# A change to a kernel

A Trainium2 kernel in raw Bass. Each change is traced through the code before it is run; then its result is given, and at the end why.

## The inputs

From the reference program:

~~~python
D_MODEL = 1024
BATCH = 1
SEQ = 1024
DEPTH = 1
DEC_BATCH = 1
DEC_SEQ = 64
PAST_LEN = 512
CHUNK = 64
D_MIX = D_MODEL
D_CONV = D_MIX // 4
D_ATT = D_MIX // 2
D_SC = D_MIX - D_CONV - D_ATT
N_HEADS_B = 8
HEAD_DIM_B = D_ATT // N_HEADS_B
CONV_A_WIDTH = 31
CONV_C_WIDTH = 3
BAND_CHUNKS = 8
BAND_PAST = BAND_CHUNKS * CHUNK
REL_CLIP = 128
N_REL = 2 * REL_CLIP + 1
N_MEM = 256
N_HEADS_X = 4
HEAD_DIM_X = D_MODEL // N_HEADS_X
D_FF = 4 * D_MODEL
EPS = 1e-6
NEG = -1e30
IN_COLS = 2 * D_CONV + 3 * D_ATT + 3 * D_SC
SPLITS = (D_CONV, 2 * D_CONV, 2 * D_CONV + D_ATT, 2 * D_CONV + 2 * D_ATT, 2 * D_CONV + 3 * D_ATT,
          2 * D_CONV + 3 * D_ATT + D_SC, 2 * D_CONV + 3 * D_ATT + 2 * D_SC)
kernel_name = 'hybrid_streaming_encoder_step'
~~~

The reference program's inputs, by name, type and shape:

~~~text
x_prompt: float32 [1, 1024, 1024]
x_sample: float32 [1, 64, 1024]
cache_conv_a: float32 [1, 1, 30, 256]
cache_band_k: float32 [1, 1, 512, 8, 64]
cache_band_v: float32 [1, 1, 512, 8, 64]
cache_conv_c: float32 [1, 1, 2, 256]
cache_mem_k: float32 [1, 1, 256, 4, 256]
cache_mem_v: float32 [1, 1, 256, 4, 256]
mem_prompt: float32 [1, 256, 1024]
norm_mix: float32 [1, 1024]
w_in: float32 [1, 1024, 2816]
conv_a_w: float32 [1, 31, 256]
conv_a_b: float32 [1, 256]
ln_a_g: float32 [1, 256]
ln_a_b: float32 [1, 256]
q_norm: float32 [1, 64]
k_norm: float32 [1, 64]
rel_bias: float32 [1, 8, 257]
conv_c_w: float32 [1, 3, 256]
out_norm: float32 [1, 1024]
w_out: float32 [1, 1024, 1024]
norm_x: float32 [1, 1024]
norm_mem: float32 [1, 1024]
w_xq: float32 [1, 1024, 1024]
w_xk: float32 [1, 1024, 1024]
w_xv: float32 [1, 1024, 1024]
xq_norm: float32 [1, 256]
xk_norm: float32 [1, 256]
w_xo: float32 [1, 1024, 1024]
norm_ff: float32 [1, 1024]
w_up: float32 [1, 1024, 4096]
w_down: float32 [1, 4096, 1024]
~~~

## The kernel

This version passes the check below. Parts that the changes do not touch are left out, as marked.

~~~python
from contextlib import ExitStack
import numpy as np
import concourse.bass as bass
from concourse import mybir
F32 = mybir.dt.float32
F32R = mybir.dt.float32r
ACT = mybir.ActivationFunctionType
ALU = mybir.AluOpType
AX = mybir.AxisListType
P = 128
D = 1024
KT = D // P
SEQ, DEC = 1024, 64
NCH = 3
CH = 364
T = NCH * CH
TOK = SEQ + DEC
NMEM = 256
CA = 30
CC = 2
# ... lines 21 to 23 left out
BC = [(0, 384, (0, 1, 2)), (384, 768, (3, 4, 5)), (768, T, (6, 7, 8))]
# ... lines 25 to 32 left out
S_MEM, S_IN, S_OUT, S_XQ, S_XO, S_UP = 0, 16, 38, 46, 54, 62
# ... lines 34 to 37 left out
class Semaphores:
    def __init__(self, sem):
# ... lines 40 to 49 left out
        self.tile_done = sem("tile_done")
        self.tile_read = sem("tile_read")
        self.stat_done = sem("stat_done")
# ... lines 53 to 55 left out
        self.bc_used = sem("bc_used")
# ... lines 57 to 71 left out
        self.mem_stored = sem("mem_stored")
# ... lines 73 to 125 left out
        self.xs_sq = sem("xs_sq")
        self.xs_sum = sem("xs_sum")
        self.xkv_in0 = sem("xkv_in0")
        self.xkv_in1 = sem("xkv_in1")
        self.xkv_hi = sem("xkv_hi")
        self.xkv_lo = sem("xkv_lo")
        self.xq_hi = sem("xq_hi")
        self.xq_lo = sem("xq_lo")
# ... lines 134 to 141 left out
        self.x_pv = sem("x_pv")
        self.x_ohi = sem("x_ohi")
        self.x_olo = sem("x_olo")
        self.o_pad = sem("o_pad")
# ... lines 146 to 152 left out
        self.Q, self.K, self.V, self.KC, self.VC = Q, K, V, KC, VC
class CrossOperands:
    def __init__(self, Q, KV):
        self.Q, self.KV = Q, KV
def build(nc, xT, memT, slabs, par, rbrev, ctxa, ctxc, kcT, vc, mkcT, mvc,
          o_y, o_ca, o_cc, o_k, o_v, o_kc, o_vc, o_mk, o_mv):
    ctx = ExitStack()
    with ctx:
        base = (nc.sbuf_base + 31) // 32 * 32
        TB = 4 * T
        A0, B0, Y0, W0 = base, base + 16 * TB, base + 32 * TB, base + 40 * TB
        R0 = W0 + 3 * 8192
        def at(name, shape, dt, off):
            return nc.alloc_sbuf_tensor_at(name, shape, dt, offset=off, align_bytes=16)
# ... lines 167 to 170 left out
        Y = at("Y", [P, KT * T], F32, Y0)
        RAW = at("w_raw", [P, 2, D], F32, W0)
# ... lines 173 to 196 left out
        MX = [at("mem_hi", [P, 8 * NMEM], F32R, B0 + 8192), at("mem_lo", [P, 8 * NMEM], F32R, B0 + 16384)]
        MSQ = at("mem_sq", [P, 8, NMEM], F32, B0 + 24576)
        KV = at("mem_kv", [P, 16, NMEM], F32, B0 + 32768)
        VMN = at("mem_v", [P, 2, D], F32, B0 + 49152)
        MSUM = at("mem_sum", [P, NMEM], F32, B0 + 57344)
        RM = at("mem_rstd", [P, NMEM], F32, B0 + 60416)
        def slot(name, i, dt=F32):
            return at(name, [P, T], dt, B0 + i * TB)
        UEW = CA + SEQ + CA + DEC
        UE = at("ua_ext", [P, 2, UEW], F32, B0)
        CAW = UEW - CA
        CAV = at("conv_acc", [P, 2, CAW], F32, B0 + 9216)
        QKV = [slot(f"q_raw{j}", 12 + j) for j in range(4)] + [slot(f"k_raw{j}", 8 + j) for j in range(4)] \
# ... lines 210 to 212 left out
        AT = []
        for r in range(2):
            o = A0 + 8 * r * TB
            AT.append(BandOperands(
                Q=[at(f"q_hi{r}", [P, T], F32R, o), at(f"q_lo{r}", [P, T], F32R, o + TB)],
                K=[at(f"k_hi{r}", [P, T], F32R, o + 2 * TB), at(f"k_lo{r}", [P, T], F32R, o + 3 * TB)],
                V=[at(f"v_hi{r}", [P, 9, P], F32R, o + 4 * TB), at(f"v_lo{r}", [P, 9, P], F32R, o + 4 * TB + 4608)],
                KC=[at(f"kc_hi{r}", [P, 512], F32R, o + 4 * TB + 9216),
                    at(f"kc_lo{r}", [P, 512], F32R, o + 4 * TB + 11264)],
                VC=[at(f"vc_hi{r}", [P, 4, P], F32R, o + 4 * TB + 13312),
                    at(f"vc_lo{r}", [P, 4, P], F32R, o + 4 * TB + 15360)]))
        SS = [at(f"scores{r}", [P, 2, 640], F32, B0 + 5120 * r) for r in range(2)]
        BIAS = [at("bias0", [P, 2, 640], F32, B0 + 10240), at("bias1", [P, 2, 640], F32, W0 + 18432)]
        PT = [[at(f"pt_{n}{r}", [P, 4, 256], F32R, W0 + 4096 * (2 * r + x)) for x, n in enumerate(("hi", "lo"))]
              for r in range(2)]
        PT5 = [[at("pt5_hi0", [P, 256], F32R, W0 + 16384), at("pt5_lo0", [P, 256], F32R, W0 + 17408)],
               [at("pt5_hi1", [P, 256], F32R, W0 + 23552), at("pt5_lo1", [P, 256], F32R, B0 + 15360)]]
# ... lines 230 to 232 left out
        BX = at("bias_ext", [8, 768], F32, B0 + 5 * TB)
        ext_d = nc.dram_tensor("bias_ext_d", [8, 768], F32, kind="Internal").ap()
        rep_d = nc.dram_tensor("bias_rep_d", [P, 8 * 768], F32, kind="Internal").ap()
        y1_d = nc.dram_tensor("y1_d", [KT, P, T], F32, kind="Internal").ap()
        OS = [at(f"o_sq{i}", [P, T], F32, A0 + i * TB) for i in range(2)]
# ... lines 238 to 251 stand in the diff
        def y(i):
            return Y[:, i * T:(i + 1) * T]
        Y4, Y5 = y(4), y(5)
        PS = ctx.enter_context(nc.psum_tensor("ps", [P, 8, 512], F32))
        s = Semaphores(sem)
        w_in = [s.w_in0, s.w_in1]
        xkv_in = [s.xkv_in0, s.xkv_in1]
# ... lines 259 to 262 left out
        def chunks(ap):
            return ap.rearrange("p (c n) -> p c n", n=CH)
        def act_split(e, sl, par, tile_needed):
            e.wait_ge(w_in[par], 16 * ((sl // 2) + 1) if isinstance(sl, int) else sl * 8 + 16 - 8 * par)
            e.wait_ge(s.tile_done, tile_needed)
            e.activation(WH[:, par], RAW[:, par], ACT.Copy).then_inc(s.w_hi, 1)
        def dve_split(e, sl, par):
            e.wait_ge(s.w_hi, sl + 1)
            e.tensor_tensor(WL[:, par], RAW[:, par], WH[:, par].bitcast(F32), ALU.subtract).then_inc(s.w_lo, 1)
        def act_split2(e, sl, par):
            e.wait_ge(w_in[par], 8 * (sl - par) + 16)
            e.activation(W2[0][:, par], RAW2[:, par], ACT.Copy).then_inc(s.w_hi, 1)
# ... lines 275 to 277 left out
        def pe_part(e, par, wpar, X, ks, W=None, k0=0, woff=0, first=True, last=True, kwait=None):
            wh, wl = W or (WH, WL)
            for n, k in enumerate(ks):
                if kwait is not None:
                    kwait(k)
                w = slice(woff + k * P, woff + (k + 1) * P)
                for m, (wt, xt) in enumerate(((wh, X[0]), (wh, X[1]), (wl, X[0]))):
# ... lines 285 to 288 left out
            if last:
                ins.then_inc(s.tile_done, 1)
        def pe_tile(e, par, wpar, X, nk=KT, **more):
            pe_part(e, par, wpar, X, range(nk), **more)
        class Count:
            def __init__(self):
                self.stat = 0
# ... lines 296 to 298 left out
            def used(self, n):
                return n - self.other
        def pe_stat(e, cnt, pairs, rhs, bc_seen):
            if cnt.stat:
                e.wait_ge(s.stat_read, cnt.stat)
            if bc_seen:
                e.wait_ge(s.bc_used, bc_seen)
            for b, t0 in enumerate(BLK):
                for n, src in enumerate(pairs):
                    ins = e.matmul(PS[:, 6, 2 * b:2 * b + 2], src[:, t0:t0 + P], rhs[:, :],
# ... lines 309 to 318 stand in the diff
                if c == 1:
                    e.wait_ge(s.stat_read, cnt.stat)
                if c == 2:
                    used(n - 1)
                bank = 6 if c == 1 else 7
                for b in blocks:
                    ins = e.transpose(PS[:, bank, BLK[b] - lo:BLK[b] - lo + P], src(b), ID[:, :])
                ins.then_inc(s.bc_done, 1)
                cnt.bc += 1
        def act_bcast(e, cnt, dst):
            for c, (lo, hi, blocks) in enumerate(BC):
                bank = 6 if c == 1 else 7
                e.wait_ge(s.bc_done, cnt.bc + 1)
                e.activation(dst[:, lo:hi], PS[:, bank, 0:hi - lo], ACT.Copy).then_inc(s.bc_used, 1)
                cnt.bc += 1
        def act_root(e, cnt, dim):
            e.wait_ge(s.stat_done, cnt.stat + 1)
            if cnt.rc:
                e.wait_ge(s.rc_done, cnt.rc)
            e.activation(CRT[:, :], PS[:, 6, 0:18:2], ACT.Sqrt, bias=EPSC[:, :], scale=1.0 / dim)\
                .then_inc(s.stat_read, 1)
            cnt.stat += 1
            cnt.rc += 1
        def dve_recip(e, cnt):
            e.wait_ge(s.stat_read, cnt.stat + 1)
            if cnt.bc:
                e.wait_ge(s.bc_done, cnt.bc)
            e.reciprocal(CRC[:, :], CRT[:, :]).then_inc(s.rc_done, 1)
            cnt.stat += 1
            cnt.rc += 1
# ... lines 349 to 388 left out
        def _(sp):
            for par in range(2):
                sp.dma_start(RAW[:, par], slabs[par]).then_inc(w_in[par], 16)
            def load(i, buf):
                for par in range(2):
                    sp.wait_ge(s.w_lo, i * 2 + par - 1)
                    sp.dma_start(buf[:, par], slabs[bass.ds(i * 2 + par, 1)].rearrange("o p c -> p (o c)"))\
                        .then_inc(w_in[par], 16)
            with sp.Fori(1, S_OUT // 2) as i:
                load(i, RAW)
            sp.wait_ge(s.pv_done, 27)
# ... lines 400 to 418 stand in the diff
                load(i, RAW)
        @block.gpsimd
        def _(g):
            g.dma_start(MR[:, :, :], memT.rearrange("k p n -> p k n")).then_inc(s.mem_in, 16)
            g.dma_start(PAR[:, :], par).then_inc(s.params_in, 16)
            for k in range(KT):
# ... lines 425 to 427 left out
                if k == 0:
# ... lines 429 to 434 left out
                    for n, (ap, value) in enumerate((
# ... lines 436 to 440 left out
            g.dma_start(o_mk.rearrange("k p n -> p k n"), KV[:, 0:8]).then_inc(s.mem_stored, 16)
            g.wait_ge(s.mv_cp, 4)
            g.dma_start(o_mv.rearrange("a p n -> p a n"), VMN[:, :, :]).then_inc(s.mem_stored, 16)
            g.wait_ge(s.stat_done, 3)
# ... lines 445 to 453 left out
            g.tensor_scalar(BX[:, :], BX[:, :], -1.0, 0.0, ALU.mult, ALU.add).then_inc(s.bx_done, 1)
# ... lines 455 to 468 left out
            def load_bias(j):
                if j >= 2:
                    g.wait_ge(s.ttr_done, 18 * (j - 1))
                else:
                    g.wait_ge(s.gn_done, 4)
                    g.wait_ge(s.w_lo, S_OUT)
                    g.wait_ge(s.tile_done, S_OUT)
# ... lines 476 to 483 left out
            def load_cache(j):
                if j == 0:
                    g.wait_ge(s.gn_done, 4)
                    g.wait_ge(s.stat_done, 14)
# ... lines 488 to 491 left out
            g.wait_ge(s.tile_read, S_IN + 22)
# ... lines 493 to 505 left out
            for k in range(KT):
                g.wait_ge(s.tile_read, S_OUT + k + 1)
# ... lines 508 to 510 left out
            g.wait_ge(s.xq_lo, 4)
# ... lines 512 to 516 left out
            for m in range(KT):
                g.wait_ge(s.tile_read, td(N_G - 1) + m + 1)
# ... lines 519 to 523 left out
        def _(e):
            cnt = Count()
            for par in range(2):
                e.wait_ge(w_in[par], 16)
                e.activation(WH[:, par], RAW[:, par], ACT.Copy).then_inc(s.w_hi, 1)
# ... lines 529 to 533 left out
            e.activation(MSQ[:, :, :], MR[:, :, :], ACT.Square).then_inc(s.mem_sq, 1)
# ... lines 535 to 540 left out
            e.wait_ge(s.stat_done, 1)
# ... lines 542 to 546 left out
            e.activation(RM[:, :], PS[:, 7, 0:NMEM], ACT.Copy).then_inc(s.bc_used, 1)
# ... lines 548 to 550 left out
            e.activation(TT[:, :], y(0), ACT.Square).then_inc(s.sq_done, 1)
            with e.Fori(1, 8) as i:
# ... lines 553 to 556 left out
                e.activation(TT[:, :], Y[:, bass.ds(i * T, T)], ACT.Square).then_inc(s.sq_done, 1)
            e.wait_ge(s.tile_read, 8)
            e.activation(MSQ[:, :, :], KV[:, 0:8], ACT.Square).then_inc(s.kq_sq, 1)
# ... lines 560 to 565 left out
            e.wait_ge(s.stat_done, cnt.stat + 1)
# ... lines 567 to 570 left out
            def sigmoid(i):
                e.wait_ge(s.tile_read, S_IN + 2 + 2 * i)
# ... lines 573 to 581 left out
            def group_sq(n, tiles, ready, cnt_ready):
                e.wait_ge(ready, cnt_ready)
                e.wait_ge(s.stat_done, cnt.stat)
                e.activation(TT[:, :], tiles[0], ACT.Square).then_inc(s.g_sq, 1)
                e.activation(Y4, tiles[1], ACT.Square).then_inc(s.g_sq, 1)
            for i in range(4, 22):
# ... lines 588 to 594 left out
                if 11 <= i <= 18:
                    j = i - 11
                    e.wait_ge(s.tile_read, S_IN + 10 + j + 1)
                    e.wait_ge(s.stat_done, cnt.stat)
                    e.activation(TT[:, :], QKV[j][:, :], ACT.Square).then_inc(s.qk_sq, 1)
                    e.wait_ge(s.stat_done, cnt.stat + 1)
# ... lines 601 to 603 left out
                if i == 19:
                    e.wait_ge(s.stat_done, cnt.stat + 1)
                    e.activation(CRT[:, :], PS[:, 6, 0:18:2], ACT.Copy, scale=1.0 / 256).then_inc(s.stat_read, 1)
# ... lines 607 to 623 left out
            def cache_hi(j):
# ... lines 625 to 628 left out
                e.activation(r.KC[0][:, :], RKC[:, :], ACT.Copy).then_inc(s.kc_hi, 1)
                e.activation(r.VC[0][:, :, :], RVC[:, :, :], ACT.Copy).then_inc(s.kc_hi, 1)
            def q_hi(j):
                e.wait_ge(s.q_nrm, 3 * j + 3)
                e.activation(AT[j % 2].Q[0][:, :], QKV[j][:, :], ACT.Copy).then_inc(s.qk2_hi, 1)
            def k_hi(j):
                e.wait_ge(s.k_nrm, 3 * j + 3)
                e.activation(AT[j % 2].K[0][:, :], QKV[4 + j][:, :], ACT.Copy).then_inc(s.qk2_hi, 1)
            def v_hi(j, c):
# ... lines 638 to 641 left out
                e.activation(r.V[0][:, 3 * c:3 * c + nb], PS[:, bank, 0:nb * P].rearrange("p (b n) -> p b n", n=P),
                             ACT.Copy).then_inc(s.v_hi, 1)
                if c == 2:
                    e.activation(r.V[0][0:64, 8], PS[0:64, bank, 256:384], ACT.Copy).then_inc(s.v_hi, 1)
# ... lines 646 to 658 left out
            def exps(n):
                _, cols, _ = keys(n)
# ... lines 661 to 667 left out
            def o_out(n):
                j, b = divmod(n, 9)
                e.wait_ge(s.pv_done, n + 1)
                for h in range(2):
                    rows = slice(64 * h, 64 * h + 64)
                    q0, c0_, w = (P * b, h * P, P) if b < 8 else (SEQ, h * P + 64, 64)
                    e.activation(y(2 + j)[rows, q0:q0 + w], PS[rows, 7, c0_:c0_ + w], ACT.Copy).then_inc(s.o_used, 1)
            def pt_hi(n):
                for p in range(pieces(n)):
# ... lines 677 to 681 left out
                    e.activation(pt_piece(0, n, p), PS[0:rows, 4 + p, 0:w], ACT.Copy).then_inc(s.pt_hi, 1)
            def o_square(i):
# ... lines 684 to 687 left out
                e.activation(OS[min(i, 1)][:, :], y(2 + i), ACT.Square).then_inc(s.o_sq, 1)
            def b_hi(k):
                e.wait_ge(s.kv_out, 128)
                e.wait_ge(s.v_lo, 16)
                e.activation(B[0][:, k * T:(k + 1) * T], y(k), ACT.Copy).then_inc(s.b_hi, 1)
# ... lines 693 to 699 left out
            for n in range(N_U):
# ... lines 701 to 716 left out
                if n in (32, 33):
                    act_split2(e, S_OUT + n - 32, n - 32)
# ... lines 719 to 724 left out
            act_root(e, cnt, 512)
# ... lines 726 to 729 left out
            def residual(t0, i, par, norm, acc0):
                m = i * 2 + par
                e.wait_ge(s.tile_read, m + (t0 + 1))
                e.wait_ge(s.acc_done, m + acc0)
                act_split(e, m + (t0 + 2), par, m + (t0 + 1))
                e.activation(A[0][:, bass.ds(m * T, T)], Y[:, bass.ds(m * T, T)], ACT.Copy,
                             scale=PAR[:, bass.ds(m + _cols[norm], 1)]).then_inc(s.a_hi, 1)
                e.activation(TT[:, :], Y[:, bass.ds(m * T, T)], ACT.Square).then_inc(s.sq_done, 1)
            with e.Fori(0, 4) as i:
                for par in range(2):
                    residual(S_OUT, i, par, "norm_x", 8)
# ... lines 741 to 774 stand in the diff
                    e.wait_ge(s.x_t, u - 1)
                    e.wait_ge(s.x_rec, u - 1)
                for b in range(xblocks(u)):
# ... lines 778 to 783 stand in the diff
                e.wait_ge(s.x_t, 5 * h + (2 * g + 2 if g < 2 else 5))
                if q:
                    e.wait_ge(s.x_pv, q)
                    e.wait_ge(s.x_ptlo, q)
                k = 2 + 2 * (q % 2)
                e.activation(XPT[0][:, :, 0:w], PS[:, k:k + 2, 0:w], ACT.Copy).then_inc(s.x_pthi, 1)
            def xo_hi(q):
                h, g = divmod(q, 3)
                e.wait_ge(s.x_pv, q + 1)
                for d in range(2):
# ... lines 794 to 801 stand in the diff
                q, last = xgroup(u)
                if last:
                    xpt_hi(q)
                if u + 2 < N_XU:
                    xexp(u + 2)
# ... lines 807 to 815 stand in the diff
            xo_hi(done)
            cnt.bc += 12
            with e.Fori(0, 4) as i:
                for par in range(2):
                    residual(S_XO, i, par, "norm_ff", 16)
            def hidden(t, h0, j, slot):
                e.wait_ge(s.tile_read, t + (j + 1))
                e.activation(HID[:, :], HID[:, :], ACT.Square).then_inc(s.h_sq, 1)
                e.wait_ge(s.h_sq, h0 + (j + 1))
                e.activation(B[0][:, (slot + j) * T:(slot + j + 1) * T], HID[:, :], ACT.Copy).then_inc(s.h_hi, 1)
            def mlp_group(g, half):
                if not isinstance(g, int) or g < N_G - 1:
                    for j in range(4):
                        act_split(e, su(g) + (j + 2), j % 2, tu(g) + (j + 1))
                        hidden(tu(g), g * 4 + 4, j, 4 * (1 - half))
                for j in range(4 if not isinstance(g, int) or g < N_G - 1 else 2):
                    act_split(e, sd(g) + (j + 2), j % 2, td(g) + (2 * j + 2))
            act_root(e, cnt, D)
            act_bcast(e, cnt, RSTD)
            for j in range(4):
                act_split(e, S_UP + j + 2, j % 2, S_UP + j + 1)
                hidden(S_UP, 0, j, 0)
            with e.Fori(0, 3) as i:
# ... lines 839 to 843 left out
        def _(e):
            cnt = Count()
            dve_split(e, 0, 0)
            dve_split(e, 1, 1)
# ... lines 848 to 854 left out
            e.tensor_reduce(MSUM[:, :], MSQ[:, :, :].rearrange("p k n -> p n k"), AX.X, ALU.add).then_inc(s.mem_sum, 1)
# ... lines 856 to 861 left out
            def add_sq(n):
                e.wait_ge(s.sq_done, n + 1)
                e.tensor_tensor(ACC[:, :], ACC[:, :], TT[:, :], ALU.add).then_inc(s.acc_done, 1)
            def mem_evac(t, par):
                e.wait_ge(s.tile_done, t + 1)
                e.tensor_tensor(KV[:, bass.ds(t, 1)].rearrange("p o n -> p (o n)"), PS[:, 3 * par, 0:NMEM],
                                RM[:, :], ALU.mult).then_inc(s.tile_read, 1)
# ... lines 869 to 872 left out
            e.wait_ge(s.bc_used, 1)
# ... lines 874 to 891 left out
            def evac(i, dst):
                e.wait_ge(s.tile_done, S_IN + i + 1)
                e.wait_ge(s.bc_used, 4)
                e.tensor_tensor(chunks(dst), ps_tile(i % 2), chunks(RSTD[:, :]), ALU.mult).then_inc(s.tile_read, 1)
# ... lines 896 to 905 left out
            e.wait_ge(s.stat_read, cnt.stat + 1)
# ... lines 907 to 911 left out
            e.wait_ge(s.tile_read, S_MEM + 8)
# ... lines 913 to 918 left out
            def glu(i):
                e.wait_ge(s.sig_done, i + 1)
                e.wait_ge(s.tile_read, S_IN + 1 + 2 * i)
                if i == 0:
                    e.wait_ge(s.stat_done, 3)
# ... lines 924 to 959 left out
            def conv_c(i, gate, h3, out):
                for j in range(3):
                    w = par_col("conv_c_w", 2 * j + i)
                    src = y(i)[:, j:j + T - CC]
                    if j == 0:
# ... lines 965 to 967 left out
                        e.tensor_scalar(gate[:, 0:T - CC], src, w, None, ALU.mult).then_inc(s.c3_done, 1)
# ... lines 969 to 972 left out
            def group_sum(n):
                e.wait_ge(s.g_sq, 2 * n + 2)
                e.tensor_tensor(TT[:, :], TT[:, :], Y4, ALU.add).then_inc(s.g_sum, 1)
            for i in range(4, 22):
# ... lines 977 to 981 left out
                elif i in (5, 8):
# ... lines 983 to 985 left out
                    e.wait_ge(s.tile_read, S_IN + i + 1)
# ... lines 987 to 990 left out
                elif i in (6, 9):
# ... lines 992 to 995 left out
                    e.wait_ge(s.tile_read, S_IN + i + 1)
# ... lines 997 to 1000 left out
                else:
                    if i == 10:
                        e.wait_ge(s.mem_stored, 32)
# ... lines 1004 to 1009 left out
                if i == 12:
                    cnt.bc += 3
                    for c in range(2):
                        e.wait_ge(s.bc_used, cnt.bc)
# ... lines 1014 to 1018 left out
                if i == 19:
                    cnt.stat += 1
                    cnt.bc += 3
                    for h in range(2):
                        e.wait_ge(s.bc_used, cnt.bc)
                        e.tensor_tensor(y(h), y(h), BCM[:, :], ALU.subtract).then_inc(s.xa_sub, 1)
                    group_sum(1)
                if i == 20:
                    dve_recip(e, cnt)
                    cnt.bc += 3
                    for h in range(2):
                        e.wait_ge(s.bc_used, cnt.bc)
# ... lines 1031 to 1038 left out
                if i == 21:
                    dve_recip(e, cnt)
                    cnt.bc += 3
                    for h in range(2):
                        e.wait_ge(s.bc_used, cnt.bc)
# ... lines 1044 to 1046 left out
            def heads_nrm(dst, gain, done, c):
                lo, hi, _ = BC[c]
# ... lines 1049 to 1061 left out
            def cache_lo(j):
                r = AT[j % 2]
                for n, (dst, src) in enumerate(((r.KC, RKC[:, :]), (r.VC, RVC[:, :, :]))):
                    e.wait_ge(s.kc_hi, 2 * j + n + 1)
                    full = (slice(None),) * len(dst[0].shape)
                    e.tensor_tensor(dst[1][full], src, dst[0][full].bitcast(F32), ALU.subtract).then_inc(s.kc_lo, 1)
            def qk_lo(j, n):
                dst, src = ((AT[j % 2].Q, QKV[j]), (AT[j % 2].K, QKV[4 + j]))[n]
                e.wait_ge(s.qk2_hi, 2 * j + n + 1)
                e.tensor_tensor(dst[1][:, :], src[:, :], dst[0][:, :].bitcast(F32), ALU.subtract).then_inc(s.qk2_lo, 1)
# ... lines 1072 to 1086 left out
            def biased(n):
                _, cols, off = keys(n)
# ... lines 1089 to 1099 left out
            def normalise(n):
                _, cols, _ = keys(n)
# ... lines 1102 to 1123 left out
            e.wait_ge(s.stat_done, 14)
# ... lines 1125 to 1127 left out
            def o_add(i):
                e.wait_ge(s.o_sq, i + 1)
                e.wait_ge(s.o_sum, i - 1)
                e.tensor_tensor(OS[0][:, :], OS[0][:, :], OS[1][:, :], ALU.add).then_inc(s.o_sum, 1)
# ... lines 1132 to 1142 left out
            for n in range(N_U):
# ... lines 1144 to 1158 left out
                if n in (33, 34):
                    dve_split2(e, S_OUT + n - 33, n - 33)
# ... lines 1161 to 1163 left out
            dve_recip(e, cnt)
            cnt.bc += 3
            cnt.other = 36
            e.wait_ge(s.bc_used, cnt.used(cnt.bc))
# ... lines 1168 to 1175 left out
            def residual(t0, i, par, norm, src_in, acc0, src0=0):
                m = i * 2 + par
                e.wait_ge(s.tile_done, m + (t0 + 1))
                e.wait_ge(src_in, m * 16 + (16 + src0))
                ym = Y[:, bass.ds(m * T, T)]
                e.tensor_tensor(chunks(ym), ps_tile(par), chunks(ym), ALU.add).then_inc(s.tile_read, 1)
                e.wait_ge(s.a_hi, m + (acc0 + 1))
                e.wait_ge(s.tile_read, m + (t0 + 1))
# ... lines 1184 to 1188 left out
                e.tensor_tensor(ACC[:, :], ACC[:, :], TT[:, :], ALU.add).then_inc(s.acc_done, 1)
            e.wait_ge(s.acc_zero, 1)
            with e.Fori(0, 4) as i:
                for par in range(2):
                    residual(S_OUT, i, par, "norm_x", s.x2_in, 8)
                    dve_split(e, i * 2 + (S_OUT + 2 + par), par)
            def xevac(i):
                e.wait_ge(s.tile_done, S_XQ + i + 1)
                e.wait_ge(s.y1_out, 16 * (i + 1))
                e.wait_ge(s.sq_done, 16)
                e.wait_ge(s.a_lo, 16)
# ... lines 1200 to 1214 stand in the diff
                    for k in range(2):
                        ins = e.scalar_tensor_tensor(y(2 * h + k)[:, lo:hi], y(2 * h + k)[:, lo:hi],
                                                     GQ[:, 1 + k:2 + k], PS[:, 6 if c == 1 else 7, 0:hi - lo],
# ... lines 1218 to 1240 stand in the diff
                e.wait_ge(s.x_s, u + 1)
                if u >= 2:
                    e.wait_ge(s.x_exp, xexps(u - 1))
                e.tensor_reduce(MIN[:, m:m + nb], PS[:, u % 2, 0:nb * NMEM].rearrange("p (b k) -> p b k", k=NMEM),
                                AX.X, ALU.min).then_inc(s.x_min, 1)
            def xnorm(u):
                nb = xblocks(u)
                m = 2 * (u % 2)
                e.wait_ge(s.x_exp, xexps(u + 1))
                if u >= 2:
                    e.wait_ge(s.x_p, u - 1)
                e.reciprocal(REC[:, m:m + nb], SUM[:, m:m + nb]).then_inc(s.x_rec, 1)
                e.wait_ge(s.x_rec, u + 1)
# ... lines 1254 to 1259 stand in the diff
                e.wait_ge(s.x_pthi, q + 1)
                e.tensor_tensor(XPT[1][:, :, 0:w], PS[:, k:k + 2, 0:w], XPT[0][:, :, 0:w].bitcast(F32),
                                ALU.subtract).then_inc(s.x_ptlo, 1)
            def xo_lo(q):
                h, g = divmod(q, 3)
                for d in range(2):
                    lo, c, w = (512 * g, 0, 512) if g < 2 else (SEQ, 64, 64)
                    col = (2 * h + d) * T + lo
# ... lines 1268 to 1277 stand in the diff
                    xnorm(u + 1)
                if u + 2 < N_XU:
                    xmin(u + 2)
                q, last = xgroup(u)
                if last:
                    xpt_lo(q)
                if done is not None:
                    xo_lo(done)
# ... lines 1286 to 1300 stand in the diff
            xo_lo(done)
            e.wait_ge(s.tile_read, S_XO)
            e.memset(ACC[:, :], 0.0).then_inc(s.acc_zero, 1)
            e.wait_ge(s.acc_zero, 2)
            with e.Fori(0, 4) as i:
                for par in range(2):
                    residual(S_XO, i, par, "norm_ff", s.y1_in, 16)
                    dve_split(e, i * 2 + (S_XO + 2 + par), par)
            def relu(t, j, h0):
                e.wait_ge(s.tile_done, t + 1)
                e.wait_ge(s.h_lo, h0 + j)
                e.wait_ge(s.tile_read, t)
                e.scalar_tensor_tensor(chunks(HID[:, :]), ps_tile(j % 2), 0.0, chunks(RSTD[:, :]),
                                       ALU.max, ALU.mult).then_inc(s.tile_read, 1)
# ... lines 1315 to 1319 left out
            def down(g, j):
                for k in range(2):
                    m = 2 * j + k
                    e.wait_ge(s.tile_done, td(g) + (m + 1))
                    e.wait_ge(s.tile_read, td(g) + m)
                    e.tensor_tensor(chunks(y(m)), ps_tile(k), chunks(y(m)), ALU.add).then_inc(s.tile_read, 1)
                    if k == 0:
                        continue
                    if not isinstance(g, int) or g < N_G - 1 or j < 2:
                        dve_split(e, sd(g) + (j + 2), j % 2)
            def mlp_group(g, half):
                if not isinstance(g, int) or g < N_G - 1:
                    for j in range(4):
                        relu(tu(g) + j, j, g * 4 + 4)
                        dve_split(e, su(g) + (j + 2), j % 2)
# ... lines 1335 to 1337 left out
            dve_recip(e, cnt)
            cnt.bc += 3
            e.wait_ge(s.bc_used, cnt.used(cnt.bc))
# ... lines 1341 to 1350 left out
        def _(e):
            cnt = Count()
            e.wait_ge(s.const_ready, 6)
            def mem_tile(par):
# ... lines 1355 to 1359 left out
                ins.then_inc(s.tile_done, 1)
# ... lines 1361 to 1366 left out
            ins.then_inc(s.stat_done, 1)
# ... lines 1368 to 1375 left out
            with e.Fori(1, 8) as i:
                for par in range(2):
                    e.wait_ge(s.w_lo, i * 2 + par + 1)
                    e.wait_ge(s.tile_read, i * 2 + par - 1)
                    mem_tile(par)
            def win_tile(i):
                e.wait_ge(s.w_lo, S_IN + i + 1)
                e.wait_ge(s.tile_read, S_IN + i - 1)
                pe_tile(e, i % 2, i % 2, A, kwait=(lambda k: e.wait_ge(s.a_lo, k + 1)) if i == 0 else None)
            def rc_wait(n):
                return lambda: e.wait_ge(s.rc_done, n)
            def crc(b):
# ... lines 1388 to 1391 left out
            pe_bcast(e, cnt, crc, rc_wait(1))
            e.wait_ge(s.kq_sq, 1)
            e.wait_ge(s.bc_used, cnt.bc)
# ... lines 1395 to 1400 left out
            ins.then_inc(s.stat_done, 1)
# ... lines 1402 to 1404 left out
            e.wait_ge(s.stat_read, cnt.stat)
# ... lines 1406 to 1422 left out
            n_rc = 1
            for i in range(3, 22):
# ... lines 1425 to 1434 left out
                if i == 12:
                    n_rc += 1
                    pe_bcast(e, cnt, crc, rc_wait(n_rc))
                if i == 19:
# ... lines 1439 to 1441 left out
                    pe_bcast(e, cnt, lambda b: CRT[:, b:b + 1].to_broadcast([P, P]), lambda: e.wait_ge(s.stat_read, st))
                if i == 20:
# ... lines 1444 to 1446 left out
                    pe_bcast(e, cnt, crc, rc_wait(n_rc))
                if i == 21:
# ... lines 1449 to 1451 left out
                    pe_bcast(e, cnt, crc, rc_wait(n_rc))
# ... lines 1453 to 1468 left out
            def scores(n):
                j, b = divmod(n, 9)
                r = AT[j % 2]
                tiles, cols, _ = keys(n)
# ... lines 1473 to 1477 left out
                q0 = P * b if b < 8 else TOK - P
# ... lines 1479 to 1490 left out
            def transposes(n):
                tiles, cols, _ = keys(n)
# ... lines 1493 to 1504 left out
            def values(n):
                j, b = divmod(n, 9)
                r = AT[j % 2]
                tiles, cols, _ = keys(n)
# ... lines 1509 to 1525 left out
            def used(n):
                k = n - N_ACT_BC
                if k <= 0:
                    e.wait_ge(s.bc_used, n)
                    return
                j, k = divmod(k, 9)
                if k == 0:
                    j, k = j - 1, 9
                if k <= 3:
                    e.wait_ge(s.q_nrm, 3 * j + k)
                elif k <= 6:
                    e.wait_ge(s.k_nrm, 3 * j + k - 3)
                else:
                    e.wait_ge(s.v_lo, 4 * j + k - 6 + (k == 9))
            N_ACT_BC = cnt.bc
            e.wait_ge(s.tile_read, S_OUT)
# ... lines 1542 to 1560 left out
            def out_part(i, ks, first, base):
                e.wait_ge(s.w_lo, S_OUT + i + 1)
# ... lines 1563 to 1567 left out
            n_rc += 1
# ... lines 1569 to 1571 left out
            pe_bcast(e, cnt, crc, rc_wait(n_rc))
            out_part(0, K_O, False, 4)
            out_part(1, K_O, False, 4)
            with e.Fori(1, 4) as i:
                for par in range(2):
                    e.wait_ge(s.w_lo, i * 2 + (S_OUT + par + 1))
                    e.wait_ge(s.tile_read, i * 2 + (S_OUT + par - 1))
                    pe_tile(e, par, par, B)
            def xq_tile(i):
                e.wait_ge(s.w_lo, S_XQ + i + 1)
                e.wait_ge(s.tile_read, S_XQ + i - 1)
                pe_tile(e, i % 2, i % 2, A, kwait=(lambda k: e.wait_ge(s.a_lo, 9 + k)) if i == 0 else None)
            def xq_stat(h):
                e.wait_ge(s.xs_sum, h + 1)
                pe_stat(e, cnt, (XSQ[0][:, :],), ONE, cnt.used(cnt.bc))
            xq_tile(0)
            e.wait_ge(s.acc_done, 16)
            pe_stat(e, cnt, (ACC[:, :],), ONE, cnt.used(cnt.bc))
            assert cnt.stat == N_STAT_X, cnt.stat
            n_rc += 1
            pe_bcast(e, cnt, crc, rc_wait(n_rc))
# ... lines 1593 to 1606 stand in the diff
                    e.wait_ge(s.xkv_lo, h + 1)
                if u >= 2:
                    e.wait_ge(s.x_exp, xexps(u - 1))
                for b in range(xblocks(u)):
                    q0 = P * (2 * p + b) if p < 4 else TOK - P
                    for n, (k, qx, kx) in enumerate((k, qx, kx) for k in range(2) for qx, kx in ((0, 0), (1, 0), (0, 1))):
                        ins = e.matmul(PS[:, u % 2, b * NMEM:(b + 1) * NMEM], r.Q[qx][:, k * T + q0:k * T + q0 + P],
                                       r.KV[kx][:, kk, k * NMEM:(k + 1) * NMEM], start=(n == 0), stop=(n == 5))
                ins.then_inc(s.x_s, 1)
            def xtransposes(u):
                q, _ = xgroup(u)
# ... lines 1618 to 1620 left out
                for b in range(xblocks(u)):
                    c = (u % 5 % 2) * 2 + b if u % 5 < 4 else 0
                    for k in range(2):
                        ins = e.transpose(PS[:, 2 + 2 * (q % 2) + k, c * P:(c + 1) * P],
                                          XS[:, u % 2, b, k * P:(k + 1) * P], ID[:, :])
# ... lines 1626 to 1632 stand in the diff
                if q:
                    e.wait_ge(s.x_olo, 2 * q)
                else:
                    e.wait_ge(s.bc_used, cnt.used(cnt.bc))
                for d in range(2):
                    for n, (k, vx, px) in enumerate((k, vx, px) for k in range(2) for vx, px in ((0, 0), (0, 1), (1, 0))):
                        v0 = k * NMEM + d * P
# ... lines 1640 to 1648 stand in the diff
                if done is not None:
                    xvalues(done)
                if u + 2 < N_XU:
                    xscores(u + 2)
                if u == 0:
                    n_rc += 1
                    pe_bcast(e, cnt, crc, rc_wait(n_rc))
# ... lines 1656 to 1661 left out
            for i in range(2):
                if i:
                    e.wait_ge(s.x_ptlo, N_XQ)
                e.wait_ge(s.w_lo, S_XO + i + 1)
# ... lines 1666 to 1669 left out
            with e.Fori(1, 4) as i:
                for par in range(2):
                    e.wait_ge(s.w_lo, i * 2 + (S_XO + par + 1))
                    e.wait_ge(s.tile_read, i * 2 + (S_XO + par - 1))
                    pe_tile(e, par, par, B)
            def up(t, sl, j, kwait=None):
                e.wait_ge(s.w_lo, sl + (j + 1))
                e.wait_ge(s.tile_read, t + (j - 1))
                pe_tile(e, j % 2, j % 2, A, kwait=kwait)
            def mlp_group(g, half):
# ... lines 1680 to 1683 left out
                for j in range(4):
                    for k in range(2):
                        e.wait_ge(s.w_lo, sd(g) + (j + 1))
                        e.wait_ge(s.tile_read, td(g) + (2 * j + k - 1))
# ... lines 1688 to 1692 left out
            pe_bcast(e, cnt, crc, rc_wait(n_rc))
# ... lines 1694 to 1757 left out
~~~

## The check

Each version is built for the chip and then run in the instruction-level simulator with its race detector on. The run must end, and the outputs must be finite and agree with the reference within bounds. A version can fail by a data race, a semaphore race, a deadlock, NaN or inf, wrong values, a read of memory that it has not written, or a refusal by the build. The simulator fills memory that was never written with NaN and refuses most reads of bytes that still belong to an earlier tile.

## Change 1, to the kernel above

~~~diff
--- before.py
+++ after.py
@@ -238,14 +238,13 @@
         RAW2 = at("w_raw_b", [P, 2, D], F32, A0 + 2 * TB)
         W2 = [at("w_hi_b", [P, 2, D], F32R, A0 + 2 * TB + 8192), at("w_lo_b", [P, 2, D], F32R, A0 + 2 * TB + 16384)]
         XSQ = [at(f"xq_sq{i}", [P, T], F32, B0 + (6 + i) * TB) for i in range(2)]
-        CX = []
-        for r in range(2):
-            o = A0 + 8 * r * TB
+        CX, XR = [], []
+        for h, (q0, kv0) in enumerate(((B0 + 2 * TB, B0 + 10 * TB), (A0 + 8 * TB, A0 + 12 * TB), (A0, A0 + 4 * TB))):
             CX.append(CrossOperands(
-                Q=[at(f"xq_hi{r}", [P, 2 * T], F32R, o), at(f"xq_lo{r}", [P, 2 * T], F32R, o + 2 * TB)],
-                KV=[at(f"xkv_hi{r}", [P, 4, 512], F32R, o + 4 * TB),
-                    at(f"xkv_lo{r}", [P, 4, 512], F32R, o + 4 * TB + 8192)]))
-        XR = [at(f"xkv_raw{r}", [P, 4, 512], F32, A0 + 8 * r * TB + 4 * TB + 8192) for r in range(2)]
+                Q=[at(f"xq_hi{h}", [P, 2 * T], F32R, q0), at(f"xq_lo{h}", [P, 2 * T], F32R, q0 + 2 * TB)],
+                KV=[at(f"xkv_hi{h}", [P, 4, 512], F32R, kv0), at(f"xkv_lo{h}", [P, 4, 512], F32R, kv0 + 8192)]))
+            XR.append(at(f"xkv_raw{h}", [P, 4, 512], F32, kv0 + 8192))
+        CX, XR = CX + CX[1:2], XR + XR[1:2]
         XPT = [at("xpt_hi", [P, 2, 512], F32R, W0 + 8192), at("xpt_lo", [P, 2, 512], F32R, W0 + 8192 + 4096)]
         XS = at("x_scores", [P, 2, 2, NMEM], F32, W0 + 16384)
         HID = TT
@@ -309,10 +308,13 @@
                                    start=(n == 0), stop=(n == len(pairs) - 1))
             ins.then_inc(s.stat_done, 1)
             cnt.stat += 1
-        def pe_bcast(e, cnt, src, first_wait, used=None):
-            used = used or (lambda n: e.wait_ge(s.bc_used, cnt.used(n)))
-            first_wait()
-            for c, (lo, hi, blocks) in enumerate(BC):
+        def pe_bcast(e, cnt, src, first_wait=None, chunks=(0, 1, 2)):
+            def used(n):
+                e.wait_ge(s.bc_used, cnt.used(n))
+            if first_wait is not None:
+                first_wait()
+            for c in chunks:
+                lo, hi, blocks = BC[c]
                 n = cnt.bc
                 if c == 0:
                     used(n)
@@ -400,19 +402,26 @@
             load(S_OUT // 2, RAW2)
             sp.wait_ge(s.pv_done, N_U)
             load(S_OUT // 2 + 1, RAW)
-            with sp.Fori(S_OUT // 2 + 2, S_XO // 2) as i:
-                load(i, RAW)
-            sp.wait_ge(s.mem_stored, 32)
-            for h in range(4):
-                if h < 2:
-                    sp.wait_ge(s.tile_done, S_XO)
-                else:
-                    sp.wait_ge(s.x_pv, 3 * (h - 1))
+            def load_kv(h):
                 for n, src in enumerate((o_mk[2 * h:2 * h + 2].rearrange("k p n -> p k n"),
                                          o_mv[:, :, h * 256:(h + 1) * 256].rearrange("a p n -> p a n"),
                                          mkcT[2 * h:2 * h + 2].rearrange("k p n -> p k n"),
                                          mvc[:, :, h * 256:(h + 1) * 256].rearrange("a p n -> p a n"))):
-                    sp.dma_start(XR[h % 2][:, n].rearrange("p (k n) -> p k n", k=2), src).then_inc(xkv_in[h % 2], 16)
+                    sp.dma_start(XR[h][:, n].rearrange("p (k n) -> p k n", k=2), src).then_inc(xkv_in[h % 2], 16)
+            with sp.Fori(S_OUT // 2 + 2, S_XQ // 2 + 1) as i:
+                load(i, RAW)
+            sp.wait_ge(s.mem_stored, 32)
+            sp.wait_ge(s.tile_done, S_XQ)
+            load_kv(0)
+            with sp.Fori(S_XQ // 2 + 1, S_XO // 2) as i:
+                load(i, RAW)
+            sp.wait_ge(s.tile_done, S_XO)
+            load_kv(1)
+            sp.wait_ge(s.xkv_hi, 1)
+            load_kv(2)
+            sp.wait_ge(s.xkv_hi, 2)
+            sp.wait_ge(s.x_pv, 6)
+            load_kv(3)
             sp.wait_ge(s.x_pv, 9)
             load(S_XO // 2, RAW2)
             with sp.Fori(S_XO // 2 + 1, N_SLABS // 2) as i:
@@ -741,34 +750,19 @@
             act_root(e, cnt, D)
             act_bcast(e, cnt, RSTD)
             N_BC_X = cnt.bc
+            def x_place(h):
+                if h == 3:
+                    e.wait_ge(s.x_pv, 6)
+                else:
+                    e.wait_ge(s.tile_done, S_XQ if h == 0 else S_XO)
             def xq_hi(h):
-                if h >= 2:
-                    e.wait_ge(s.x_pv, 3 * (h - 1))
-                else:
-                    e.wait_ge(s.tile_done, S_XO)
+                x_place(h)
                 e.wait_ge(s.bc_used, cnt.used(N_BC_X + 3 * h + 3))
-                e.activation(CX[h % 2].Q[0][:, :], Y[:, 2 * h * T:(2 * h + 2) * T], ACT.Copy).then_inc(s.xq_hi, 1)
+                e.activation(CX[h].Q[0][:, :], Y[:, 2 * h * T:(2 * h + 2) * T], ACT.Copy).then_inc(s.xq_hi, 1)
             def xkv_hi(h):
-                if h >= 2:
-                    e.wait_ge(s.x_pv, 3 * (h - 1))
+                x_place(h)
                 e.wait_ge(xkv_in[h % 2], 64 * (h // 2 + 1))
-                e.activation(CX[h % 2].KV[0][:, :, :], XR[h % 2][:, :, :], ACT.Copy).then_inc(s.xkv_hi, 1)
-            for i in range(8):
-                if i < 6:
-                    act_split(e, S_XQ + i + 2, i % 2, S_XQ + i + 1)
-                h = i // 2
-                if i == 7:
-                    xq_hi(0)
-                if i % 2:
-                    for k in range(2):
-                        e.wait_ge(s.tile_read, S_XQ + 2 * h + k + 1)
-                        if h:
-                            e.wait_ge(s.stat_done, cnt.stat)
-                        e.activation(XSQ[k][:, :], y(2 * h + k), ACT.Square).then_inc(s.xs_sq, 1)
-                if i == 7:
-                    xkv_hi(0)
-                if i % 2 == 0 and i:
-                    act_root(e, cnt, 256)
+                e.activation(CX[h].KV[0][:, :, :], XR[h][:, :, :], ACT.Copy).then_inc(s.xkv_hi, 1)
             def xexp(u):
                 e.wait_ge(s.x_min, u + 1)
                 if u >= 2:
@@ -778,6 +772,25 @@
                     m = 2 * (u % 2) + b
                     e.activation(XS[:, u % 2, b], PS[:, u % 2, b * NMEM:(b + 1) * NMEM], ACT.Exp, bias=MIN[:, m:m + 1],
                                  scale=-1.0, accum_out=SUM[:, m:m + 1]).then_inc(s.x_exp, 1)
+            for i in range(8):
+                if i < 6:
+                    act_split(e, S_XQ + i + 2, i % 2, S_XQ + i + 1)
+                h = i // 2
+                if i == 7:
+                    xexp(0)
+                    xexp(1)
+                if i % 2:
+                    for k in range(2):
+                        e.wait_ge(s.tile_read, S_XQ + 2 * h + k + 1)
+                        if h:
+                            e.wait_ge(s.stat_done, cnt.stat)
+                        e.activation(XSQ[k][:, :], y(2 * h + k), ACT.Square).then_inc(s.xs_sq, 1)
+                if i == 5:
+                    xq_hi(0)
+                if i == 6:
+                    xkv_hi(0)
+                if i % 2 == 0 and i:
+                    act_root(e, cnt, 256)
             def xpt_hi(q):
                 h, g = divmod(q, 3)
                 w = 512 if g < 2 else P
@@ -794,8 +807,6 @@
                     lo, c, w = (512 * g, 0, 512) if g < 2 else (SEQ, 64, 64)
                     col = (2 * h + d) * T + lo
                     e.activation(B[0][:, col:col + w], PS[:, 6 + d, c:c + w], ACT.Copy).then_inc(s.x_ohi, 1)
-            xexp(0)
-            xexp(1)
             act_root(e, cnt, 256)
             done = None
             for u in range(N_XU):
@@ -807,9 +818,8 @@
                 if done is not None:
                     xo_hi(done)
                 done = q if last else None
-                if u % 5 == 1 and u < 15:
+                if u in (0, 6, 11):
                     xq_hi(u // 5 + 1)
-                if u % 5 == 2 and u < 15:
                     xkv_hi(u // 5 + 1)
                 if u in (17, 18):
                     act_split2(e, S_XO + u - 17, u - 17)
@@ -1200,15 +1210,16 @@
                 e.tensor_tensor(chunks(y(i)), ps_tile(i % 2), chunks(RSTD[:, :]), ALU.mult).then_inc(s.tile_read, 1)
             def xq_lo(h):
                 e.wait_ge(s.xq_hi, h + 1)
-                e.tensor_tensor(CX[h % 2].Q[1][:, :], Y[:, 2 * h * T:(2 * h + 2) * T], CX[h % 2].Q[0][:, :].bitcast(F32),
+                e.tensor_tensor(CX[h].Q[1][:, :], Y[:, 2 * h * T:(2 * h + 2) * T], CX[h].Q[0][:, :].bitcast(F32),
                                 ALU.subtract).then_inc(s.xq_lo, 1)
             def xkv_lo(h):
                 e.wait_ge(s.xkv_hi, h + 1)
-                e.tensor_tensor(CX[h % 2].KV[1][:, :, :], XR[h % 2][:, :, :], CX[h % 2].KV[0][:, :, :].bitcast(F32),
+                e.tensor_tensor(CX[h].KV[1][:, :, :], XR[h][:, :, :], CX[h].KV[0][:, :, :].bitcast(F32),
                                 ALU.subtract).then_inc(s.xkv_lo, 1)
-            def xq_nrm(h):
+            def xq_nrm(h, chunks):
                 e.wait_ge(s.xs_sq, 2 * h + 2)
-                for c, (lo, hi, _) in enumerate(BC):
+                for c in chunks:
+                    lo, hi, _ = BC[c]
                     e.wait_ge(s.bc_done, cnt.bc + 1)
                     if c == 0:
                         e.wait_ge(s.tile_read, S_XQ + 2 * h + 2)
@@ -1218,23 +1229,6 @@
                                                      ALU.mult, ALU.mult)
                     ins.then_inc(s.bc_used, 1)
                     cnt.bc += 1
-            dve_recip(e, cnt)
-            cnt.bc += 3
-            e.wait_ge(s.bc_used, cnt.used(cnt.bc))
-            for i in range(8):
-                if i < 6:
-                    dve_split(e, S_XQ + i + 2, i % 2)
-                xevac(i)
-                h = i // 2
-                if i % 2:
-                    if h == 3:
-                        xq_lo(0)
-                    if h:
-                        xq_nrm(h - 1)
-                    e.wait_ge(s.xs_sq, 2 * h + 2)
-                    e.tensor_tensor(XSQ[0][:, :], XSQ[0][:, :], XSQ[1][:, :], ALU.add).then_inc(s.xs_sum, 1)
-                if i % 2 == 0 and i:
-                    dve_recip(e, cnt)
             def xmin(u):
                 nb = xblocks(u)
                 m = 2 * (u % 2)
@@ -1254,6 +1248,31 @@
                 e.tensor_tensor(XS[:, u % 2, 0:nb], XS[:, u % 2, 0:nb],
                                 REC[:, m:m + nb].unsqueeze(2).to_broadcast([P, nb, NMEM]), ALU.mult)\
                     .then_inc(s.x_p, 1)
+            dve_recip(e, cnt)
+            cnt.bc += 3
+            e.wait_ge(s.bc_used, cnt.used(cnt.bc))
+            for i in range(8):
+                if i < 6:
+                    dve_split(e, S_XQ + i + 2, i % 2)
+                xevac(i)
+                h = i // 2
+                if i % 2:
+                    if h == 3:
+                        xmin(0)
+                        xmin(1)
+                        xnorm(0)
+                    if h:
+                        xq_nrm(h - 1, (0, 1))
+                    e.wait_ge(s.xs_sq, 2 * h + 2)
+                    e.tensor_tensor(XSQ[0][:, :], XSQ[0][:, :], XSQ[1][:, :], ALU.add).then_inc(s.xs_sum, 1)
+                if i % 2 == 0 and i:
+                    if i > 2:
+                        xq_nrm(i // 2 - 2, (2,))
+                    dve_recip(e, cnt)
+                if i == 5:
+                    xq_lo(0)
+                if i == 6:
+                    xkv_lo(0)
             def xpt_lo(q):
                 w = 512 if q % 3 < 2 else P
                 k = 2 + 2 * (q % 2)
@@ -1268,10 +1287,7 @@
                     e.wait_ge(s.x_ohi, 2 * q + d + 1)
                     e.tensor_tensor(B[1][:, col:col + w], PS[:, 6 + d, c:c + w], B[0][:, col:col + w].bitcast(F32),
                                     ALU.subtract).then_inc(s.x_olo, 1)
-            xkv_lo(0)
-            xmin(0)
-            xmin(1)
-            xnorm(0)
+            xq_nrm(2, (2,))
             done = None
             for u in range(N_XU):
                 if u + 1 < N_XU:
@@ -1286,15 +1302,16 @@
                 done = q if last else None
                 if u == 0:
                     dve_recip(e, cnt)
-                    xq_nrm(3)
+                    xq_nrm(3, (0, 1, 2))
+                if u == 8:
                     for X in B:
                         e.wait_ge(s.stat_done, N_STAT_X + 4)
                         e.wait_ge(s.xs_sum, 4)
+                        e.wait_ge(s.x_pv, 3)
                         e.memset(X[:, :].bitcast(F32).rearrange("p (k t) -> p k t", t=T)[:, :, TOK:T], 0.0)\
                             .then_inc(s.o_pad, 1)
-                if u % 5 == 1 and u < 15:
+                if u in (0, 6, 11):
                     xq_lo(u // 5 + 1)
-                if u % 5 == 2 and u < 15:
                     xkv_lo(u // 5 + 1)
                 if u in (17, 18):
                     dve_split2(e, S_XO + u - 17, u - 17)
@@ -1593,14 +1610,15 @@
             xq_tile(1)
             for h in range(3):
                 xq_tile(2 * h + 2)
+                if h:
+                    pe_bcast(e, cnt, crc, chunks=(2,))
                 xq_stat(h)
                 xq_tile(2 * h + 3)
                 n_rc += 1
-                pe_bcast(e, cnt, crc, rc_wait(n_rc))
-            xq_stat(3)
+                pe_bcast(e, cnt, crc, rc_wait(n_rc), chunks=(0, 1))
             def xscores(u):
                 h, p = divmod(u, 5)
-                r = CX[h % 2]
+                r = CX[h]
                 kk = 0 if p < 4 else 2
                 if p == 0:
                     e.wait_ge(s.xq_lo, h + 1)
@@ -1626,7 +1644,7 @@
                 ins.then_inc(s.x_t, 1)
             def xvalues(q):
                 h, g = divmod(q, 3)
-                r = CX[h % 2]
+                r = CX[h]
                 vv = 1 if g < 2 else 3
                 w = 512 if g < 2 else P
                 e.wait_ge(s.x_ptlo, q + 1)
@@ -1640,9 +1658,12 @@
                         ins = e.matmul(PS[:, 6 + d, 0:w], r.KV[vx][:, vv, v0:v0 + P], XPT[px][:, k, 0:w],
                                        start=(n == 0), stop=(n == 5))
                 ins.then_inc(s.x_pv, 1)
-            e.wait_ge(s.tile_read, S_XO)
+            e.wait_ge(s.tile_read, S_XO - 1)
             xscores(0)
             xscores(1)
+            e.wait_ge(s.tile_read, S_XO)
+            pe_bcast(e, cnt, crc, chunks=(2,))
+            xq_stat(3)
             done = None
             for u in range(N_XU):
                 xtransposes(u)
~~~

### Trace

1. Hunks in order.
   - Placement: heads get their own `CX`/`XR`. Head 0 is in B, 1 in upper A, 2 in lower A, and 3 reuses 1.
   - `pe_bcast`: drops `used`, gains `chunks`, so a broadcast can be issued in parts (banks 7, 6, 7).
   - SP: `load_kv(0)` moves before the last xq slab loads; heads 2 and 3 get new waits (`xkv_hi`).
   - ACT: `x_place`, `xexp(0)`/`xexp(1)` at i=7, `xq_hi(0)` at i=5, `xkv_hi(0)` at i=6, later heads at u=0, 6, 11.
   - DVE: `xq_nrm` is split by chunk, `xmin`/`xnorm(0)` move into i=7, and the pad memset moves to u=8 with `x_pv` 3.
   - PE: chunk 2 is postponed by one tile, scores 0 and 1 precede `xq_stat(3)`, and the wait becomes `S_XO - 1`.

2. Ranges, with TB=4368. Head 0 Q is B0+2TB to 6TB. KV is 16384 bytes, about 3.75TB, so B0+10TB to 13.75TB. XSQ holds 6TB to 8TB. Head 1 takes A0+8TB to 12TB and 12TB to 15.75TB; head 2 takes A0 to 4TB and 4TB to 7.75TB. No two live ranges meet, and each `XR` is its head's KV low half as before.

3. Can head 0 enter B while the out-projection still reads it? Those tiles are 38 to 45. `load_kv(0)` and `x_place(0)` both wait `tile_done` 46, so all eight are complete. Heads 1 and 2 overwrite A, read by xq tiles 46 to 53; `tile_done` 54 covers that. Closed.

4. Does the output in B trample head 0? `xo_hi(0..2)` write B[0] tiles 0 and 1 (0 to 2TB), and `xo_lo` writes B0+8TB to 10TB; both are outside. Head 1 writes tiles 2 and 3, over Q hi and KV hi, but `xo_hi(3)` waits `x_pv` 4, past all head 0 scores and values. The Trainium skill page on TensorE says matmuls start and complete in program order. Head 3 reaches XSQ only long after `xq_stat(3)`.

5. The memset of columns TOK to T crosses Q0, KV0 and XSQ tiles. At u=8 it waits `stat_done` N_STAT_X+4, `xs_sum` 4 and `x_pv` 3. `xvalues(2)` is issued by PE at u=5 and needs `x_ptlo` 3 and `x_olo` 4, both from DVE by u=4, so DVE at u=8 cannot stall. Output columns end at SEQ+64=TOK, so the pads are disjoint. The printed `xo` code waits on no `o_pad`.

6. Are the shared DMA semaphores safe? `xkv_in0` serves heads 0 and 2 and `xkv_in1` serves 1 and 3. `load_kv(2)` waits `xkv_hi` 1, given after ACT met 64; `load_kv(3)` waits `xkv_hi` 2. The second 64 therefore cannot fill the first wait. Head 3's bytes also wait `x_pv` 6, the end of head 1. RAW2/W2 cover A0+2TB to about 7.6TB and their load waits `x_pv` 9, the end of head 2.

7. SP deadlock? The first loop loads i=21 to 23 (slabs 42 to 47). Tile 45 needs only slab 45, so `tile_done` 46 arrives; then i=24 to 26 follow. None of those slabs is needed earlier.

8. Broadcast order, head 0: PE does tile 3, c0, c1, then tile 4, c2, then `xq_stat(1)`, which waits for all three `bc_used`. DVE at i=3 consumes c0 and c1; at i=4 it runs `xevac(4)`, consumes c2, then `dve_recip`. Tile 4 comes before c2 on PE, so no cycle. In c2, `used(n - 1)` has n=base+2, hence c0 released, right for bank 7. Bank 6 is rewritten by the stat only after full `bc_used`. CRC is safe: `dve_recip` waits `bc_done` through c2. Head 1 is the same at i=5, 6.

9. Could the postponed chunk be read too early by `xq_hi(0)`? It waits N_BC_X+3, and DVE passes that at i=4 before `xq_lo(0)` at i=5. `xkv_lo(0)` follows ACT's `xkv_hi(0)` at i=6. Both engines agree in order.

10. Early scores: `tile_read` 53 means `xevac(6)` has emptied banks 0 to 2; tile 7 uses 3 to 5, while scores use 0 and 1. No bank conflict. Their waits `xq_lo` 1 and `xkv_lo` 1 come from DVE i=5 and 6. DVE i=7 then does `xevac(7)`, `xmin(0)`, `xmin(1)`, `xnorm(0)`; ACT i=7 does the two `xexp` before its squares. PE next waits `tile_read` 54, already given, then c2 of head 2, released when DVE takes c0. DVE takes c0/c1, waits `xs_sq` 8, adds, then takes c2; `xq_stat(3)` gets `xs_sum` 4. No circle.

11. Does the early `xexp` overwrite a live weight? XS is 4096 bytes at W0+16384. If WL is the third 8192-byte weight buffer from W0 (its line is left out), XS is its par 0 half, last used by tile 6, which PE completed before scores, `x_s` and `x_min`. Tile 7 uses par 1. XPT comes after transposes, hence after tile 7. MIN, SUM and REC addresses are left out and nothing printed shows them shared.

12. Later heads: u=0 `xq_hi(1)` waits N_BC_X+6, already consumed. PE first needs head 1 at `xscores(5)` in u=3, head 2 at u=8 (made at u=6), head 3 at u=13 (made at u=11). `xq_hi(3)` waits `x_pv` 6, from `xvalues(5)` in u=10, which depends on DVE up to u=9. Closed.

13. Names: inside `pe_bcast` and `xq_nrm`, `chunks` hides the reshape helper, but neither printed body calls it. A caller passing `used` could exist only among left-out lines; printed callers pass none. Instruction operands keep their engines, memories and shapes.

14. The riskiest new access is `xexp(0)` writing XS and scores writing banks 0 and 1 while tile 7 is still being evacuated. The `S_XO - 1` wait and PE completion order close it. No fault was found; a pass is forecast, with residual doubt over unseen lines.

Verdict before the run: it passes the check (chance of passing: 85 in 100).

### Result

The version passed the check.

## Why change 1 passed

A near version failed with a data race:

~~~text
RaceCondition: Single-core race (core 0)
WRITE(B_lo_52) without proper synchronization with prior op READ(xkv_lo0_148) which is PE instruction #4634, but this WRITE is only synchronized with PE instructions through #4627.
Prior Instruction I-9046 :  PE Matmult out=[dt.float32@ps_set+512:[[4096, 128], [1, 256]]] in=[dt.float32r@xkv_lo0_148_set:[[2048, 128], [1, 256]], dt.float32r@xq_hi0_145_set+768:[[2184, 128], [1, 128]]] start_tensor_calc=False stop_tensor_calc=False tile_size=(128, 128) tile_position=(0, 0) 
Current Instruction I-3679 : DVE Memset wait:S[xs_sum]>=4 out=[dt.float32@B_lo_52_set+1088:[[8736, 128], [1092, 8], [1, 4]]] mode=Const constant=0  update:S[o_pad]++1
~~~

From that version to this one:

~~~diff
--- before.py
+++ after.py
@@ -1304,7 +1304,9 @@
                     dve_recip(e, cnt)
                     xq_nrm(3, (0, 1, 2))
+                if u == 8:
                     for X in B:
                         e.wait_ge(s.stat_done, N_STAT_X + 4)
                         e.wait_ge(s.xs_sum, 4)
+                        e.wait_ge(s.x_pv, 3)
                         e.memset(X[:, :].bitcast(F32).rearrange("p (k t) -> p k t", t=T)[:, :, TOK:T], 0.0)\
                             .then_inc(s.o_pad, 1)
~~~

The weak place is the pad memset. Hunk 1 moves head 0 into B: `xkv_lo0` begins at B0+10·TB+8192 = B0+51872. The memset clears columns TOK to T of every tile in both B buffers. In `B_lo` (from B0+8·TB) tile 3's pad is B0+52400 to B0+52416, inside the first 1024 bytes of `xkv_lo0`, which the scores read. The Q0 pads hold columns the scores never read, but the KV0 bytes are live.

The near version ran the memset at u=0 with only `stat_done` and `xs_sum` waits, which cover XSQ. The message names the pair: a PE read of `xkv_lo0` with `xq_hi0+768` into ps+512 (bank 1), against the DVE Memset on `B_lo`. Offset 768 with bank 1 fits `xscores(3)`, issued by PE at u=1. No wait ordered it before the memset.

The rule is from the code and message: a write by one engine into bytes that another engine reads needs a wait that follows the last read. `e.wait_ge(s.x_pv, 3)` supplies it, since `xvalues(2)` is PE's last use of head 0 and the TensorE page says matmuls complete in program order. Moving to u=8 keeps DVE from waiting on work it must itself feed. Before the change, CX lay in A, so the memset met only XSQ, which the two older waits cover.

The trace in hindsight. Step 5 decided it: it saw that the memset crosses KV0, and it closed the case with `x_pv` 3 and `xvalues(2)` at u=5. Its counts hold: `x_ptlo` 3 and `x_olo` 4 both come from DVE by u=4. Step 4's "over Q hi and KV hi" is short: tile 3 of `B_lo` also covers the start of `xkv_lo0`, from B0+51872, and the `x_pv` 4 wait it cites covers that too. Step 14 named XS and the score banks as riskiest, while the near run shows the memset was the nearer break. Step 11 rested on a guess about WL, and the MIN, SUM and REC addresses are left out; the pass raises no complaint there in the simulator. Chip behaviour was not run.

To carry over. When operands move into a buffer that a later padding memset also clears, compute which pad bytes fall on live operands and check that the memset waits for the last read of them, not only for the buffers it covered before.
